# A change to a kernel

A Trainium2 kernel in raw Bass for eight cores. Each change is traced through the code before it is run; then its result is given, and at the end why.

## The inputs

From the reference program:

~~~python
D_MODEL = 2048
BATCH = 2
SEQ = 8192
DEPTH = 1
CHUNK = 64
D_MIX = D_MODEL
CONV_WIDTH = D_MIX // 2
CONV_HEADS = 8
CONV_HEAD_DIM = CONV_WIDTH // CONV_HEADS
CONV_K = 3
POOL_WIDTH = D_MIX - CONV_WIDTH
POOL_WINDOWS = (2, 4, 8, 16)
N_POOL_GROUPS = len(POOL_WINDOWS)
POOL_GROUP_DIM = POOL_WIDTH // N_POOL_GROUPS
IN_PROJ_WIDTH = 3 * CONV_WIDTH + POOL_WIDTH
D_FF = ((8 * D_MODEL // 3 + 255) // 256) * 256
EPS = 1e-6
kernel_name = "hybrid_shortconv_multiscale_pool_block"
def setup_inputs(seed: int = 0) -> dict:
    key = jax.random.key(seed)
    ks = jax.random.split(key, 16)
    L = DEPTH
    def nrm(k, shape, fan_in):
        return jax.random.normal(k, shape, jnp.float32) * (fan_in ** -0.5)
    def gain(k, shape):
        return 1.0 + 0.05 * jax.random.normal(k, shape, jnp.float32)
    return {
        "x": jax.random.normal(ks[0], (BATCH, SEQ, D_MODEL), jnp.float32),
        "ln_mix_pre": gain(ks[1], (L, D_MODEL)),
        "w_in": nrm(ks[2], (L, D_MODEL, IN_PROJ_WIDTH), D_MODEL),
        "conv_w": nrm(ks[3], (L, CONV_K, CONV_WIDTH), CONV_K),
        "pool_w": nrm(ks[4], (L, N_POOL_GROUPS, POOL_GROUP_DIM, POOL_GROUP_DIM), POOL_GROUP_DIM),
        "pool_scale": gain(ks[5], (L, POOL_WIDTH)),
        "w_out": nrm(ks[6], (L, D_MIX, D_MODEL), D_MIX),
        "ln_mix_post": gain(ks[7], (L, D_MODEL)),
        "ln_ffn_pre": gain(ks[8], (L, D_MODEL)),
        "w_gate": nrm(ks[9], (L, D_MODEL, D_FF), D_MODEL),
        "w_up": nrm(ks[10], (L, D_MODEL, D_FF), D_MODEL),
        "w_down": nrm(ks[11], (L, D_FF, D_MODEL), D_FF),
        "ln_ffn_post": gain(ks[12], (L, D_MODEL)),
    }
~~~

## The kernel

This version passes the check below. Parts that the changes do not touch are left out, as marked.

~~~python
import numpy as np
import concourse.bass as bass
import concourse.mybir as mybir
from concourse.bass_utils import run_bass_kernel_spmd
from contextlib import ExitStack
F32 = mybir.dt.float32
BF16 = mybir.dt.bfloat16
AF = mybir.ActivationFunctionType
ALU = mybir.AluOpType
N_CORES = 8
D = 2048
KC = 16
TT = 512
NTILE = 4
TOK = 2048
HALO = 16
DFF = 5632
FC = 44
EPS = 1e-6
NCONST = 160
C_G0, C_G1, C_G2, C_G3, C_CONV, C_PSC, C_INV = 0, 16, 32, 48, 64, 88, 96
STD_P = 3
class Count:
    def __init__(self, sem):
        self.sem, self.n, self.value = sem, 0, {}
    def tick(self, *events):
        self.n += 1
        for ev in events:
            self.value[ev] = self.n
        return 1
    def landed(self, *events):
        self.n += 16
        for ev in events:
            self.value[ev] = self.n
        return 16
    def at(self, *event):
        return self.value[event] if PASS["real"] else 1
    def has(self, *event):
        return event in self.value
PASS = {"real": False}
class Nothing:
    def then_inc(self, sem, n):
        return self
class Queue:
    def __init__(self, engine):
        self.engine, self.past = engine, {}
    def wait_ge(self, sem, value):
        if self.engine is None or self.past.get(sem.name, 0) >= value:
            return
        self.past[sem.name] = value
        self.engine.wait_ge(sem, value)
    def matmul(self, out, **kw):
        return self.engine.matmul(out, **kw) if self.engine is not None else Nothing()
    def activation(self, **kw):
        return self.engine.activation(**kw) if self.engine is not None else Nothing()
    def tensor_tensor(self, **kw):
        return self.engine.tensor_tensor(**kw) if self.engine is not None else Nothing()
    def tensor_scalar(self, **kw):
        return self.engine.tensor_scalar(**kw) if self.engine is not None else Nothing()
    def scalar_tensor_tensor(self, **kw):
        return self.engine.scalar_tensor_tensor(**kw) if self.engine is not None else Nothing()
    def memset(self, ap, value):
        return self.engine.memset(ap, value) if self.engine is not None else Nothing()
    def dma_start(self, **kw):
        return self.engine.dma_start(**kw) if self.engine is not None else Nothing()
class Ring:
    def __init__(self, slots):
        self.slots, self.turn, self.of, self.before, self.holder = list(slots), 0, {}, {}, {}
        self.kept = set()
    def take(self, *key, lo=0, keep=False):
        for _ in range(len(self.slots) + 1):
            if self.turn < lo:
                self.turn = lo
            s = self.slots[self.turn]
            self.turn = (self.turn + 1) % len(self.slots)
            if s not in self.kept:
                break
        else:
            raise RuntimeError("no buffer is free")
        if keep:
            self.kept.add(s)
        self.of[key], self.before[key] = s, self.holder.get(s)
        self.holder[s] = key
        return s
    def give(self, *key):
        self.kept.discard(self.of[key])
    def restart(self):
        self.turn, self.holder, self.kept = 0, {}, set()
def std_plan():
    plan, ns, nx, ng = {}, 0, 0, 0
    for m in range(1, 8 * STD_P + 1):
        st, x1, xg, closed = [], [], [], False
        if m >= 2:
            while ns < KC and 8.6 + 1.45 * ns < 1.73 * m:
                st.append(ns)
                ns += 1
                closed = ns == KC
            while nx < min(KC, ns + 4):
                x1.append(nx)
                nx += 1
            if ns == KC:
                for _ in range(3):
                    if ng < KC:
                        xg.append(ng)
                        ng += 1
        plan[m] = (st, closed, x1, xg)
    assert ns == KC
    return plan, list(range(ng, KC))
STD_PLAN, STD_REST = std_plan()
N_ACC = 3
J0 = 2
SEQ = [(par, j) for par in (0, 1) for j in range(J0)] + [(par, j) for j in range(J0, 8) for par in (0, 1)]
TAIL_PAIRS = [6, 7, 5, 0, 1, 2, 3, 4]
STEP = {pj: s for s, pj in enumerate(SEQ)}
POOLED = [s for s in range(16) if SEQ[s][1] % 2 == 1]
YP_AT = {s: s + 2 if SEQ[s][1] >= J0 or SEQ[s][0] == 1 else s + 1 for s in POOLED}
YP = {n: [s for s in POOLED if YP_AT[s] == n] for n in range(18)}
PST = {n: [s for s in POOLED if YP_AT[s] + 1 == n] for n in range(18)}
GROUPS = [(kind, f) for f in range(STD_P, 22) for kind in ("g", "u")]
NG = len(GROUPS)
CONV_OUT_AT = [3, 4, 5, 7, 8, 9, 11, 12]
N_CONV_GU = 24
STD_F = [list(range(STD_P)), list(range(STD_P - 1, -1, -1))]
HALVES = [[(f, e2) for f in STD_F[par] for e2 in range(2)] for par in range(2)]
def std_unit(p, par, f, z):
    return ("std", p, par if f == 0 else 0, f, z)
def unit_stages():
# ... lines 128 to 140 left out
    slot, before, before_sums, before_isums, turn, holder = {}, {}, [], [], [0, 1, 2, 3, 4], {}
    for st in stages:
# ... lines 143 to 151 left out
        if st[0] in ("std", "gu"):
# ... lines 153 to 158 left out
STAGES, SLOT, BEFORE, BEFORE_SUMS, BEFORE_ISUMS = unit_stages()
PLACE = {st: n for n, st in enumerate(STAGES)}
def build_program():
    nc = bass.Bass("TRN2", target_bir_lowering=False)
    xt = nc.dram_tensor("xt", [NTILE, 128, KC, TT], F32, kind="ExternalInput").ap()
    xhalo_d = nc.dram_tensor("xhalo_d", [128, KC, HALO], F32, kind="ExternalInput").ap()
    consts_d = nc.dram_tensor("consts", [128, NCONST], F32, kind="ExternalInput").ap()
    w_in_d = nc.dram_tensor("wst_in", [16, 128, 4096], F32, kind="ExternalInput").ap()
    pool_w_d = nc.dram_tensor("pool_w", [4, 256, 256], F32, kind="ExternalInput").ap()
    w_out_d = nc.dram_tensor("wst_out", [8, 128, 4096], F32, kind="ExternalInput").ap()
    w_gu_d = nc.dram_tensor("wst_gu", [44, 128, 4096], F32, kind="ExternalInput").ap()
    w_dn_d = nc.dram_tensor("wst_dn", [8, 128, 11264], F32, kind="ExternalInput").ap()
    yT = nc.dram_tensor("yT", [NTILE, 128, KC, TT], F32, kind="ExternalOutput").ap()
    wo_bf = nc.dram_tensor("wo_bf", [8, 128, 4096], BF16, kind="Internal").ap()
    wd_bf = nc.dram_tensor("wd_bf", [8, 128, 11264], BF16, kind="Internal").ap()
    rsd = nc.dram_tensor("rsd", [2, 128, TT], F32, kind="Internal").ap()
    pool_w_v = pool_w_d.rearrange("g (kc p) j -> p g kc j", p=128)
    with ExitStack() as es:
        def sb(name, shape, dt):
            return es.enter_context(nc.sbuf_tensor(name, shape, dt))
        def count(name):
            return Count(es.enter_context(nc.semaphore(name)))
        XG = sb("XG", [128, 56, TT], BF16)
        F0 = sb("F0", [128, FC, TT], BF16)
        F1 = sb("F1", [128, FC, TT], BF16)
        units = [sb(f"unit{i}", [128, 4096], BF16) for i in range(5)]
        Tt = [sb(f"tt{i}", [128, TT], F32) for i in range(10)]
# ... lines 186 to 193 left out
        banks = [es.enter_context(nc.psum_tensor(f"bank{i}", [128, TT], F32)) for i in range(8)]
        mm, ac, dv = count("mm_done"), count("act_done"), count("vec_done")
        unit_in = [count(f"unit_in{i}") for i in range(5)]
        x_in = [[count(f"x{w}_in{i}") for i in range(8)] for w in range(2)]
# ... lines 198 to 212 left out
        def ps(*key):
            return banks[bank_ring.of[key]]
        def sqv(*key):
            i = sq_ring.of.get(key, 0)
            return Tt[7 + i // 2][:].bitcast(BF16)[:, (i % 2) * TT:(i % 2 + 1) * TT]
        def sc(*key):
            return Tt[sc_ring.of.get(key, 4)]
        def gt(*key):
            return Tt[gt_ring.of.get(key, 0)]
        def cst(c):
            return consts[:, c:c + 1]
        def f32v(ap):
            return ap.bitcast(F32).rearrange("p a b -> p (a b)")
        def xg(par, k):
            return XG[:, 16 * par + k, :]
        def mixed(par, k):
            if par == 0:
                return XG[:, 32 + k, :]
            return XG[:, 48 + k, :] if k < 8 else F0[:, k - 8, :]
        def ffv(par, i):
            if par:
                lo = 2 * i if i < 4 else 2 * i + 4
                return f32v(F0[:, lo:lo + 2, :])
            if i < 12:
                return f32v(XG[:, 32 + 2 * i:34 + 2 * i, :])
            return f32v(XG[:, 2 * i:2 * i + 2, :])
        def ffv2(par, n):
            if par == 0:
                t, lo = XG, 32 + 4 * n if n < 6 else 4 * n
            else:
                t, lo = F0, 4 * n if n < 2 else 4 * n + 4
            return t[:, lo:lo + 4, :].bitcast(F32).rearrange("p (k a) b -> p k (a b)", a=2)
        def xs(k, where=0):
            return f32v(F0[:, 12 + 2 * k:14 + 2 * k, :]) if where == 0 else f32v(XG[:, 16 + 2 * k:18 + 2 * k, :])
        def xs2(n, where=0):
            t = F0[:, 12 + 4 * n:16 + 4 * n, :] if where == 0 else XG[:, 16 + 4 * n:20 + 4 * n, :]
            return t.bitcast(F32).rearrange("p (k a) b -> p k (a b)", a=2)
        def x1v(i):
            return f32v(XG[:, 2 * i:2 * i + 2, :])
        def x1v2(n):
            return XG[:, 4 * n:4 * n + 4, :].bitcast(F32).rearrange("p (k a) b -> p k (a b)", a=2)
        def nxb(i):
            return f32v((F0, F1)[i // 2][:, 40 + 2 * (i % 2):42 + 2 * (i % 2), :])
        def mov(i):
            return f32v(F1[:, 2 * i:2 * i + 2, :])
        def wide(i):
            return f32v(F1[:, 32 + 3 * i:35 + 3 * i, :])[:, 0:528]
        def vbuf(par, j):
            return f32v(F0[:, 24:27, :])[:, 0:528] if par == 1 and j >= J0 else wide(1)
        def PL(i):
            return F1[:, 12 + i, :]
        poolw = F0[:, 8:12, :].rearrange("p a b -> p (a b)").rearrange("p (g k n) -> p g k n", g=4, k=2)
        def ffa(par, f):
            return (F0, F1)[par][:, f, :]
        def unit(st):
            return units[SLOT[st]]
        def unit_at(st):
            return unit_in[SLOT[st]]
        def quad(st, n):
            return unit(st)[:, 1024 * n:1024 * n + 1024]
        def SQ(z, n):
            return units[4][:, (2 * z + n) * 1024:(2 * z + n + 1) * 1024]
        def XB(lo):
            return XG[:, lo:lo + 8, :]
        IT1, IT2, IT3 = F0[:, 36:44, :], F1[:, 20:28, :], F0[:, 28:36, :]
        def IT4(lo, hi):
            if hi <= 4:
                return F1[:, 28 + lo:28 + hi, :]
            t = Tt[lo // 2 - 2][:].bitcast(BF16).rearrange("p (k n) -> p k n", n=TT)
            return t[:, lo % 2:lo % 2 + hi - lo, :]
        def csq(i):
            t = Tt[(3, 6)[(i // 2) % 2]][:].bitcast(BF16)
            return t[:, (i % 2) * TT:(i % 2 + 1) * TT]
        def tensor_program(q):
            def bank(*key, keep=False):
                b = bank_ring.take(*key, keep=keep)
                old = bank_ring.before[key]
                if old is not None and ac.has("bank", *old):
                    q.wait_ge(ac.sem, ac.at("bank", *old))
                if old is not None and dv.has("bank", *old):
                    q.wait_ge(dv.sem, dv.at("bank", *old))
                return banks[b]
            def unit_ready(st):
                q.wait_ge(unit_at(st).sem, unit_at(st).at(*st))
            def ones_mm(out, rhs, first, end):
                return q.matmul(out, lhsT=ones[:], rhs=rhs, start=first, stop=end)
            def first_norm(t):
                b = bank("x_stat", t, keep=True)
                for kc in range(KC):
                    src = ac if kc % 2 == 0 else dv
                    q.wait_ge(src.sem, src.at("x_sq", t, kc))
                    ones_mm(b[:], sqv("x_sq", t, kc), kc == 0, kc == KC - 1).then_inc(
                        mm.sem, mm.tick(("x_stat", t, kc), ("sq", "x_sq", t, kc)))
                bank_ring.give("x_stat", t)
            def in_stage(p):
                def cols(s):
                    j = SEQ[s][1]
                    u0, u1 = ("in", p, j, 0), ("in", p, j, 1)
                    return (("C", u0, 0), ("u", u0, 1), ("v", u1, 0), ("B", u1, 1))
                def wv(st, k, col):
                    o = (2 * col + k // 8) * 1024 + (k % 8) * 128
                    return unit(st)[:, o:o + 128]
                def halos(s, keep=False):
                    b = bank("halo", s, keep=keep)
                    q.wait_ge(dv.sem, dv.at("xgh"))
                    for hi, (name, st, col) in enumerate(cols(s)[:3]):
                        unit_ready(st)
                        for k in range(KC):
                            i = q.matmul(b[:, 16 * hi:16 * hi + HALO], lhsT=wv(st, k, col), rhs=xgh[:, k, :],
                                         start=k == 0, stop=k == KC - 1)
                    i.then_inc(mm.sem, mm.tick(("halo", s)))
                def M(s, part):
                    par, j = SEQ[s]
                    if p == 0 and s == 0:
                        if part == 1:
                            return
                        bs = {c[0]: bank("in", p, s, c[0]) for c in cols(s)}
                        for two in (cols(s)[:2], cols(s)[2:]):
                            unit_ready(two[0][1])
                            for k in range(KC):
                                q.wait_ge(dv.sem, dv.at("xg", p, par, k))
                                for name, st, col in two:
                                    i = q.matmul(bs[name][:], lhsT=wv(st, k, col), rhs=xg(par, k), start=k == 0, stop=k == KC - 1)
                                    if k == KC - 1:
                                        i.then_inc(mm.sem, mm.tick(("in", p, s, name)))
                    else:
                        for name, st, col in cols(s)[2 * part:2 * part + 2]:
                            b = bank("in", p, s, name)
                            unit_ready(st)
                            for k in range(KC):
                                q.wait_ge(dv.sem, dv.at("xg", p, par, k))
                                i = q.matmul(b[:], lhsT=wv(st, k, col), rhs=xg(par, k), start=k == 0, stop=k == KC - 1)
                            done = [("in", p, s, name)]
                            if par == 1 and name == "B":
                                done += [("unit", "in", p, j, 0), ("unit", "in", p, j, 1)]
                            i.then_inc(mm.sem, mm.tick(*done))
                    if p == 0 and par == 0 and part == 0:
                        halos(s)
                def stats(s):
                    for x in PST[s]:
                        pool_stats(p, x)
                    if s >= 1:
                        head_stats(p, s - 1)
                    for x in YP[s]:
                        pool_mm(p, x)
                def plain(s, col):
                    par, j = SEQ[s]
                    name, st, c = cols(s)[col]
                    b = bank("in", p, s, name)
                    unit_ready(st)
                    for k in range(KC):
                        i = q.matmul(b[:], lhsT=wv(st, k, c), rhs=xg(par, k), start=k == 0, stop=k == KC - 1)
                    done = [("in", p, s, name)]
                    if par == 1 and name == "B":
                        done.append(("unit", "in", p, j, 1))
                        if j == 7:
                            done.append(("in_done", p, 1))
                    i.then_inc(mm.sem, mm.tick(*done))
# ... lines 371 to 395 left out
                    q.wait_ge(dv.sem, dv.at("ic22", p, j))
                    product(a, quad(st, 3), lambda k: IT4(k, k + 1)[:, 0, :], False, ("in", p, s, "u"), ("unit", "in", p, j, 0))
                    bank_ring.give("ia", p, j)
                    plain(s, 3)
                    if p == 0:
                        bank_ring.give("halo", s)
                for s in range(16):
                    if SEQ[s][1] >= J0:
                        if SEQ[s][0] == 0:
                            seven(s)
                        else:
                            plain(s, 2)
                            stats(s)
                            plain(s, 3)
                        continue
                    M(s, 0)
                    stats(s)
                    if p == 0 and s == 1:
                        first_norm(1)
                    if p == 1 and s == 0:
                        acc_stats("rs3", 0, 1)
                    M(s, 1)
            def head_stats(p, s):
                par, j = SEQ[s]
                b = bank("hst", p, s)
                q.wait_ge(ac.sem, ac.at("y_sq", p, s))
                ones_mm(b[:], sqv("y_sq", p, s), True, True).then_inc(mm.sem, mm.tick(("hst", p, s), ("sq", "y_sq", p, s)))
            def pool_mm(p, s):
                par, j = SEQ[s]
                g = j // 2
                for e2 in range(2):
                    b = bank("yp", p, s, e2)
                    q.wait_ge(dv.sem, dv.at("pl", p, par, j))
                    q.wait_ge(poolw_in.sem, poolw_in.at("poolw", p))
                    for k in range(2):
                        i = q.matmul(b[:], lhsT=poolw[:, g, k, e2 * 128:(e2 + 1) * 128], rhs=PL(4 * par + (2 * g + k) % 4),
                                     start=k == 0, stop=k == 1)
                    i.then_inc(mm.sem, mm.tick(("yp", p, s, e2)))
            def pool_stats(p, s):
                b = bank("pst", p, s)
                for e2 in range(2):
                    q.wait_ge(ac.sem, ac.at("yp_sq", p, s, e2))
                    ones_mm(b[:], sqv("yp_sq", p, s, e2), e2 == 0, e2 == 1).then_inc(
                        mm.sem, mm.tick(("pst", p, s, e2), ("sq", "yp_sq", p, s, e2)))
            def acc_stats(what, p, par):
                b = bank(what, p, par)
                q.wait_ge(dv.sem, dv.at("acc_out", what, p, par))
                ones_mm(b[:], sqv("acc_out", what, p, par), True, True).then_inc(
                    mm.sem, mm.tick((what, p, par), ("sq", "acc_out", what, p, par)))
            def chain_stat(p, par, i):
                b = bank("cst", p, par, keep=True) if i == 0 else ps("cst", p, par)
                q.wait_ge(ac.sem, ac.at("x1_sq", p, par, i))
                ones_mm(b[:], csq(i), i == 0, i == KC - 1).then_inc(mm.sem, mm.tick(("cst", p, par, i)))
                if i == KC - 1:
                    bank_ring.give("cst", p, par)
            def out_tile(p, par):
                def block(i, lo, hi):
                    st = ("out", p, par, i // 2)
                    b = bank("out", p, par, i, keep=hi < KC) if lo == 0 else ps("out", p, par, i)
                    unit_ready(st)
                    w = unit(st)[:, :].rearrange("p (k n) -> p k n", n=256)
                    for k in range(lo, hi):
                        q.wait_ge(dv.sem, dv.at("mixed", p, par, k))
                        inst = q.matmul(b[:], lhsT=w[:, k, (i % 2) * 128:(i % 2 + 1) * 128], rhs=mixed(par, k),
                                        start=k == 0, stop=k == KC - 1)
                    if hi == KC:
                        bank_ring.give("out", p, par, i)
                        inst.then_inc(mm.sem, mm.tick(("out", p, par, i), ("unit", *st)))
# ... lines 464 to 484 left out
            def std_tile(p, par):
                m = 0
                for f in STD_F[par]:
                    for e2 in range(2):
                        for z in range(2):
# ... lines 490 to 492 left out
                            for h in range(2):
# ... lines 494 to 499 left out
                                if par == 0:
# ... lines 501 to 503 left out
                                    for x in STD_PLAN[m][0]:
                                        chain_stat(p, 1, x)
            def product(b, lhs, rhs, first, *done):
                for k in range(8):
                    i = q.matmul(b[:], lhsT=lhs[:, k * 128:(k + 1) * 128], rhs=rhs(k),
                                 start=first and k == 0, stop=k == 7, skip_group_check=not first)
                i.then_inc(mm.sem, mm.tick(*done))
            def xgk(lo):
                return lambda k: XG[:, lo + k, :]
            def gu_fast(p):
                for n in range(NG + 1):
# ... lines 515 to 541 left out
                    if p == 0 and 2 <= n < 34:
                        t, kc = divmod(n - 2, KC)
                        b = bank("nx_stat", t, keep=True) if kc == 0 else ps("nx_stat", t)
                        q.wait_ge(ac.sem, ac.at("nx_sq", t, kc))
                        ones_mm(b[:], sqv("nx_sq", t, kc), kc == 0, kc == KC - 1).then_inc(
                            mm.sem, mm.tick(("nx_stat", t, kc), ("sq", "nx_sq", t, kc)))
                        if kc == KC - 1:
# ... lines 549 to 585 left out
        def scalar_program(q):
            def act(func, out, in_, *done, scale=1.0, bias=0.0):
                if func == AF.Copy:
                    return q.activation(out=out, in_=in_, func=func).then_inc(ac.sem, ac.tick(*done))
                return q.activation(out=out, in_=in_, func=func, scale=scale, bias=bias).then_inc(ac.sem, ac.tick(*done))
            def rsqrt(bank_key, n, out, *done):
                cols = out.shape[1]
                act(AF.Ln, out, ps(*bank_key)[:, 0:cols], ("bank", *bank_key), scale=1.0 / n, bias=EPS)
                q.wait_ge(ac.sem, ac.n)
                act(AF.Exp, out, out, *done, scale=-0.5)
            def sq_take(*key, lo=0):
                sq_ring.take(*key, lo=lo)
                old = sq_ring.before[key]
                if old is not None:
                    src = mm if mm.has("sq", *old) else dv
                    q.wait_ge(src.sem, src.at("sq", *old))
                return sqv(*key)
            def sc_take(*key):
                sc_ring.take(*key)
                old = sc_ring.before[key]
                if old is not None:
                    q.wait_ge(dv.sem, dv.at("sc", *old))
                return sc(*key)
            def gt_take(*key):
                gt_ring.take(*key)
                old = gt_ring.before[key]
                if old is not None:
                    q.wait_ge(dv.sem, dv.at("gt", *old))
                return gt(*key)
            def first_norm(t):
                for kc in range(KC):
                    if kc % 2 == 0:
                        out = sq_take("x_sq", t, kc)
                        q.wait_ge(x_in[0][kc // 2].sem, x_in[0][kc // 2].at("x", t, kc // 2))
                        act(AF.Square, out, xs(kc), ("x_sq", t, kc))
                    else:
                        sq_ring.take("x_sq", t, kc)
                q.wait_ge(mm.sem, mm.at("x_stat", t, KC - 1))
                rsqrt(("x_stat", t), D, Tt[t][:], ("x_rs", t))
            def heads(p, s):
                out = sc_take("head", p, s)
                q.wait_ge(mm.sem, mm.at("hst", p, s))
                rsqrt(("hst", p, s), 128, out[:], ("head", p, s))
            def pool_evac(p, s):
                for e2 in range(2):
                    q.wait_ge(mm.sem, mm.at("yp", p, s, e2))
                    if s > POOLED[0]:
                        q.wait_ge(dv.sem, dv.at("pool", p, POOLED[POOLED.index(s) - 1], e2))
                    act(AF.Copy, mov(4 + e2), ps("yp", p, s, e2)[:], ("yp", p, s, e2))
                    out = sq_take("yp_sq", p, s, e2)
                    act(AF.Square, out, ps("yp", p, s, e2)[:], ("yp_sq", p, s, e2), ("bank", "yp", p, s, e2))
            def pools(p, s):
                out = sc_take("pool", p, s)
                q.wait_ge(mm.sem, mm.at("pst", p, s, 1))
                rsqrt(("pst", p, s), 256, out[:], ("pool_rs", p, s))
            def in_stage(p):
                def folds(s):
                    par, j = SEQ[s]
                    if j >= J0 and par == 0:
                        q.wait_ge(mm.sem, mm.at("iP1", p, j))
                        q.wait_ge(dv.sem, dv.at("cu", p, s - 1))
                        act(AF.Copy, mov(0), ps("ia", p, j)[:], ("is1", p, j))
                        q.wait_ge(mm.sem, mm.at("iP5", p, j))
                        act(AF.Copy, Tt[9][:], ps("ib", p, j)[:], ("is5", p, j))
                        q.wait_ge(mm.sem, mm.at("iP6", p, j))
                        act(AF.Copy, Tt[6][:], ps("ia", p, j)[:], ("ih2", p, j))
# ... lines 652 to 675 left out
                def E1(s):
# ... lines 677 to 681 left out
                    elif s >= 1:
                        q.wait_ge(dv.sem, dv.at("pl", p, *SEQ[3 if s > 3 else s - 1]))
                    if p == 1 and s == 2 * J0 + 1:
                        q.wait_ge(y_out[5].sem, y_out[5].at("y", 0, 1, 5))
# ... lines 686 to 700 left out
                def y_square(s):
                    out = sq_take("y_sq", p, s)
                    q.wait_ge(dv.sem, dv.at("y", p, s))
                    act(AF.Square, out, mov(2 + s % 2), ("y_sq", p, s))
                if p == 1:
                    q.wait_ge(dv.sem, dv.at("xg", 1, 1, KC - 1))
                for s in range(16):
                    if p == 0 and s == 1:
# ... lines 709 to 723 left out
            def acc_rsqrt(what, p, par, out):
                q.wait_ge(mm.sem, mm.at(what, p, par))
                rsqrt((what, p, par), D, out[:], (what, p, par))
            def evac(what, p, par, i, out):
                key = (what, p, par, i)
                q.wait_ge(mm.sem, mm.at(*key))
                if i == 0:
                    act(AF.Square, Tt[2][:], ps(*key)[:], ("e_sq", *key))
                else:
                    sq = sq_take("e_sq", *key)
                    act(AF.Square, sq, ps(*key)[:], ("e_sq", *key))
                act(AF.Copy, out, ps(*key)[:], ("e", *key), ("bank", *key))
                if i == KC - 1:
                    sq_ring.take("acc_out", {"out": "rs1", "dn": "rs3"}[what], p, par)
# ... lines 738 to 752 left out
            def chain_sq(p, par, i):
                if i >= 4:
                    q.wait_ge(mm.sem, mm.at("cst", p, par, i - 4))
                q.wait_ge(dv.sem, dv.at("x1", p, par, i))
                act(AF.Square, csq(i), xs(i, par), ("x1_sq", p, par, i))
            def chain_rsqrt(p, par):
                q.wait_ge(mm.sem, mm.at("cst", p, par, KC - 1))
                rsqrt(("cst", p, par), D, Tt[1][:], ("rs2", p, par))
# ... lines 761 to 780 left out
                def silu(n):
                    f, e2 = HALVES[par][n]
                    if n >= 2:
                        f0, e0 = HALVES[par][n - 2]
                        q.wait_ge(dv.sem, dv.at("ff", p, par, 2 * f0 + e0))
                    elif par == 1:
                        q.wait_ge(dv.sem, dv.at("ff", p, 0, 4 + n))
                    q.wait_ge(mm.sem, mm.at("std", p, par, f, e2, 0))
                    act(AF.Silu, Tt[(4, 9)[n % 2]][:], ps("std", p, par, f, e2, 0)[:], ("silu", p, par, n),
                        ("bank", "std", p, par, f, e2, 0))
# ... lines 791 to 806 left out
                def fin(n, bank_key, idx):
                    if GROUPS[n][0] == "g":
                        act(AF.Silu, gt_take("gsilu", p, n, idx)[:], ps(*bank_key)[:], ("gsilu", p, n, idx), ("bank", *bank_key))
# ... lines 810 to 845 left out
            def evac_dn(p, par, i):
                if i == 0:
                    if par == 0:
                        q.wait_ge(dv.sem, dv.at("ff", p, 0, FC - 1))
                        q.wait_ge(rs_io[1].sem, rs_io[1].at("rs_out", 1))
                    else:
                        q.wait_ge(dv.sem, dv.at("acc_out", "rs3", p, 0))
                evac("dn", p, par, i, ffv(par, i))
            def dn_tile(p, par):
                for c in range(8):
                    if par == 1 and c == 0:
                        acc_rsqrt("rs3", p, 0, Tt[3])
                    if c >= 1:
                        evac_dn(p, par, 2 * c - 2)
                        evac_dn(p, par, 2 * c - 1)
                evac_dn(p, par, 14)
                evac_dn(p, par, 15)
# ... lines 863 to 877 left out
            acc_rsqrt("rs3", 1, 1, Tt[3])
        def vector_program(q):
            def tt(out, in0, in1, op, *done):
                return q.tensor_tensor(out=out, in0=in0, in1=in1, op=op).then_inc(dv.sem, dv.tick(*done))
            def stt(out, in0, scalar, in1, op1, *done):
                return q.scalar_tensor_tensor(out=out, in0=in0, scalar=scalar, in1=in1, op0=ALU.mult, op1=op1).then_inc(
                    dv.sem, dv.tick(*done))
            def own():
                q.wait_ge(dv.sem, dv.n)
            def first_norm(t):
                for kc in range(1, KC, 2):
                    old = sq_ring.before.get(("x_sq", t, kc))
                    if old is not None:
                        src = mm if mm.has("sq", *old) else ac
                        q.wait_ge(src.sem, src.at("sq", *old))
                    q.wait_ge(x_in[0][kc // 2].sem, x_in[0][kc // 2].at("x", t, kc // 2))
                    tt(sqv("x_sq", t, kc), xs(kc), xs(kc), ALU.mult, ("x_sq", t, kc))
                q.wait_ge(ac.sem, ac.at("x_rs", t))
                for kc in range(KC):
                    stt(xg(t, kc), xs(kc), cst(C_G0 + kc), Tt[t][:], ALU.mult, ("xg", 0, t, kc))
            def heads(p, s):
                par, j = SEQ[s]
                q.wait_ge(ac.sem, ac.at("head", p, s))
                q.wait_ge(dv.sem, dv.at("y", p, s))
                tt(mixed(par, j), mov(2 + s % 2), sc("head", p, s)[:], ALU.mult, ("mixed", p, par, j), ("sc", "head", p, s))
            def pools(p, s):
                par, j = SEQ[s]
                q.wait_ge(ac.sem, ac.at("pool_rs", p, s))
                for e2 in range(2):
                    c = j - 1 + e2
                    if p == 1 and par == 1 and c < 8:
                        q.wait_ge(y_out[c // 4].sem, y_out[c // 4].at("y", 0, 1, c // 4))
                    stt(mixed(par, 8 + c), mov(4 + e2), cst(C_PSC + c), sc("pool", p, s)[:], ALU.mult,
                        ("mixed", p, par, 8 + c), ("pool", p, s, e2), ("sc", "pool", p, s))
            def window_sums(p, s):
# ... lines 913 to 941 left out
            def in_stage(p):
                cu, pp = wide(0), mov(1)
                def E0(s):
# ... lines 945 to 957 left out
                    if s >= 1 and 2 * p + SEQ[s - 1][0] < NTILE - 1:
                        q.wait_ge(ac.sem, ac.at("carry_cu", 2 * p + SEQ[s - 1][0], SEQ[s - 1][1]))
                    if s >= 1:
                        q.wait_ge(dv.sem, dv.at("pp", p, s - 1))
# ... lines 962 to 966 left out
                    own()
                    q.tensor_scalar(out=pp, in0=cu[:, 2:2 + TT], scalar1=cst(C_CONV + 16 + j), scalar2=None, op0=ALU.mult).then_inc(
                        dv.sem, dv.tick(("pp0", p, s)))
                    if t > 0:
# ... lines 971 to 975 left out
                def gate(s):
                    q.wait_ge(mm.sem, mm.at("in", p, s, "B"))
                    if s >= 2:
                        q.wait_ge(ac.sem, ac.at("y_sq", p, s - 2))
                    q.wait_ge(dv.sem, dv.at("pp", p, s))
                    if s >= 2:
                        q.wait_ge(dv.sem, dv.at("mixed", p, *SEQ[s - 2]))
                    tt(mov(2 + s % 2), pp, ps("in", p, s, "B")[:], ALU.mult, ("y", p, s), ("bank", "in", p, s, "B"))
                    if SEQ[s][1] < J0:
                        window_sums(p, s)
                def sums_a(j):
                    st, z = ("in", p, j, 0), j % 2
                    q.wait_ge(unit_at(st).sem, unit_at(st).at(*st))
                    if j >= J0 + 2:
                        q.wait_ge(mm.sem, mm.at("iP6", p, j - 2))
                    tt(SQ(z, 0), quad(st, 2), quad(st, 3), ALU.add, ("iS1", p, j))
                    own()
                    tt(SQ(z, 1), SQ(z, 0), quad(st, 0), ALU.subtract, ("iS2", p, j))
# ... lines 994 to 1016 left out
                def operand_sums(s):
                    if s == J0:
                        q.wait_ge(dv.sem, dv.at("xg", p, 1, KC - 1))
                        if p == 1:
                            q.wait_ge(mm.sem, mm.at("dn", 0, 1, KC - 1))
# ... lines 1022 to 1072 left out
            def chain_scale(p, par, i):
                stt(mov(i), mov(i), cst(C_G1 + i), Tt[0][:], ALU.mult, ("ms", p, par, i))
            def chain_start(p, par):
                q.wait_ge(ac.sem, ac.at("rs1", p, par))
                q.wait_ge(ac.sem, ac.at("e", "out", p, par, 0))
                chain_scale(p, par, 0)
            def chain_x1(p, par, i):
                if i + 1 < KC:
                    q.wait_ge(ac.sem, ac.at("e", "out", p, par, i + 1))
                    chain_scale(p, par, i + 1)
                q.wait_ge(x_in[par][i // 2].sem, x_in[par][i // 2].at("x", 2 * p + par, i // 2, "r"))
                q.wait_ge(dv.sem, dv.at("ms", p, par, i))
                tt(xs(i, par), mov(i), xs(i, par), ALU.add, ("x1", p, par, i))
            def chain_xf(p, par, i):
                q.wait_ge(ac.sem, ac.at("rs2", p, par))
                if par == 1:
                    q.wait_ge(x1_out[1][i // 4].sem, x1_out[1][i // 4].at("x1", p, 1, i // 4))
                q.wait_ge(dv.sem, dv.at("x1", p, par, i))
                if par == 1 and i >= 1:
                    q.wait_ge(dv.sem, dv.at("xf", p, 1, i // 2))
                stt(xg(par, i), xs(i, par), cst(C_G2 + i), Tt[1][:], ALU.mult, ("xf", p, par, i))
# ... lines 1094 to 1113 left out
                def gated(n):
                    f, e2 = HALVES[par][n]
                    q.wait_ge(mm.sem, mm.at("std", p, par, f, e2, 1))
                    q.wait_ge(ac.sem, ac.at("silu", p, par, n))
                    tt(ffa(par, 2 * f + e2), ps("std", p, par, f, e2, 1)[:], Tt[(4, 9)[n % 2]][:], ALU.mult,
                       ("ff", p, par, 2 * f + e2), ("std_end", p, par), ("bank", "std", p, par, f, e2, 1))
# ... lines 1120 to 1146 left out
                def sums_a(n):
                    st, z = ("gu", p, n), n % 2
                    q.wait_ge(unit_at(st).sem, unit_at(st).at(*st))
                    if n >= 2:
                        q.wait_ge(mm.sem, mm.at("P6", p, n - 2))
                    tt(SQ(z, 0), quad(st, 2), quad(st, 3), ALU.add, ("S1", p, n))
                    own()
                    tt(SQ(z, 1), SQ(z, 0), quad(st, 0), ALU.subtract, ("S2", p, n))
                    tt(quad(st, 2), quad(st, 0), quad(st, 2), ALU.subtract, ("S3", p, n))
                def sums_b(n):
                    st = ("gu", p, n)
                    q.wait_ge(mm.sem, mm.at("P1", p, n))
                    q.wait_ge(dv.sem, dv.at("S3", p, n))
                    tt(quad(st, 0), quad(st, 1), SQ(n % 2, 1), ALU.subtract, ("S4", p, n))
                def fin(n, bank_key, idx, par, f):
                    if GROUPS[n][0] == "u":
                        q.wait_ge(ac.sem, ac.at("gsilu", p, n - 1, idx))
                        tt(ffa(par, f), ps(*bank_key)[:], gt("gsilu", p, n - 1, idx)[:], ALU.mult, ("ff", p, par, f),
                           ("bank", *bank_key), ("gt", "gsilu", p, n - 1, idx))
# ... lines 1166 to 1204 left out
            def tail_start(p, par):
                q.wait_ge(ac.sem, ac.at("rs3", p, par))
            def tail_scale(p, par, i):
                q.wait_ge(ac.sem, ac.at("e", "dn", p, par, i))
                stt(ffv(par, i), ffv(par, i), cst(C_G3 + i), Tt[3][:], ALU.mult, ("fs", p, par, i))
            def tail_add(i):
                q.wait_ge(dv.sem, dv.at("fs", 1, 1, i))
                q.wait_ge(x1_back[i // 2].sem, x1_back[i // 2].at("x1", i // 2))
                tt(x1v(i), ffv(1, i), x1v(i), ALU.add, ("y", i))
            def next_x(t, n, i):
                q.wait_ge(chunk_in[i].sem, chunk_in[i].at("op", t, n))
                q.wait_ge(rs_io[t].sem, rs_io[t].at("rs_in", t))
                stt(xg(t, n), Tt[i][:], cst(C_G0 + n), Tt[t][:], ALU.mult, ("xg", 1, t, n))
# ... lines 1218 to 1258 left out
        def gpsimd_program(q):
            state = {"load": 0, "conv": 0}
            def load(st):
# ... lines 1262 to 1272 left out
                    src = w_in_d[2 * st[2] + st[3]]
                elif st[0] == "out":
                    src = wo_bf[st[3]]
                    q.wait_ge(CONV_OF("wo", st[3]).sem, CONV_OF("wo", st[3]).at("wo", st[3]))
                elif st[0] == "std":
                    src = w_gu_d[2 * st[3] + st[4]]
                elif st[0] == "gu":
                    src = w_gu_d[2 * STD_P + st[2]]
                else:
                    size = 4096 if st[4] < 2 else 3072
                    src = wd_bf[st[3]][:, st[4] * 4096:st[4] * 4096 + size]
                    for i in range(4):
                        q.wait_ge(CONV_OF("wd", st[3], i).sem, CONV_OF("wd", st[3], i).at("wd", st[3], i))
                if PLACE[st] == 0:
                    q.wait_ge(x_in[0][4].sem, x_in[0][4].at("x", 0, 4))
                elif PLACE[st] < 4:
                    q.wait_ge(x_in[0][6].sem, x_in[0][6].at("x", 0, 6))
                b = 2048 if size == 4096 else 1024
                q.dma_start(out=unit(st)[:, 0:size].rearrange("p (a b) -> p a b", b=b),
                            in_=src.rearrange("p (a b) -> p a b", b=b)).then_inc(unit_in[s].sem, unit_in[s].landed(st))
            def done(*used):
                for st in used:
                    gone.add(st)
                while state["load"] < len(STAGES):
                    st = STAGES[state["load"]]
                    if BEFORE[st] is not None and BEFORE[st] not in gone:
                        return
                    load(st)
                    state["load"] += 1
            def convert(dst, src, *key):
                c = conv[state["conv"] % 4]
                conv_at[key] = state["conv"] % 4
                state["conv"] += 1
                if c.n:
                    q.wait_ge(c.sem, c.n)
                q.dma_start(out=dst, in_=src).then_inc(c.sem, c.landed(key))
            def CONV_OF(*key):
                return conv[conv_at.get(key, 0)]
            def load_pw(p):
                if p == 1:
                    q.wait_ge(mm.sem, mm.at("dn", 0, 0, KC - 1))
                q.dma_start(out=poolw, in_=pool_w_v).then_inc(poolw_in.sem, poolw_in.landed(("poolw", p)))
            def conv_out(u):
                convert(wo_bf[u].rearrange("p (a b) -> p a b", b=2048), w_out_d[u].rearrange("p (a b) -> p a b", b=2048), "wo", u)
            def conv_dn(u):
                c, i = divmod(u, 4)
                convert(wd_bf[c][:, i * 2816:(i + 1) * 2816].rearrange("p (a b) -> p a b", b=1408),
                        w_dn_d[c][:, i * 2816:(i + 1) * 2816].rearrange("p (a b) -> p a b", b=1408), "wd", c, i)
            def add_y(p, par, n):
                q.wait_ge(x1_out[par][n].sem, x1_out[par][n].at("x1", p, par, n))
                q.wait_ge(dv.sem, dv.at("fs", p, par, 2 * n + 1))
                q.dma_start(out=yT[2 * p + par][:, 2 * n:2 * n + 2, :], in_=ffv2(par, n), accum_op=ALU.add).then_inc(
                    y_out[n].sem, y_out[n].landed(("y", p, par, n)))
# ... lines 1326 to 1368 left out
        def sync_program(q):
            def load_x(t, n, where, *ev):
                c = x_in[where][n]
                q.dma_start(out=xs2(n, where), in_=xt[t][:, 2 * n:2 * n + 2, :]).then_inc(c.sem, c.landed(ev))
            def store_x1(p, par, n):
                q.wait_ge(dv.sem, dv.at("x1", p, par, 2 * n + 1))
                c = x1_out[par][n]
                q.dma_start(out=yT[2 * p + par][:, 2 * n:2 * n + 2, :], in_=xs2(n, par)).then_inc(c.sem, c.landed(("x1", p, par, n)))
            def reload_x1(n):
                q.wait_ge(x1_out[1][n].sem, x1_out[1][n].at("x1", 1, 1, n))
                c = x1_back[n]
                q.dma_start(out=x1v2(n), in_=yT[3][:, 2 * n:2 * n + 2, :]).then_inc(c.sem, c.landed(("x1", n)))
            def store_y(n):
                q.wait_ge(dv.sem, dv.at("y", 2 * n + 1))
                q.dma_start(out=yT[3][:, 2 * n:2 * n + 2, :], in_=x1v2(n)).then_inc(y_end[n].sem, y_end[n].landed(("y", n)))
            def load_chunk(t, kc, i, *ev):
                q.dma_start(out=Tt[i][:], in_=xt[t][:, kc, :]).then_inc(chunk_in[i].sem, chunk_in[i].landed(ev))
            q.dma_start(out=consts[:], in_=consts_d).then_inc(consts_in.sem, consts_in.landed(("consts",)))
            q.dma_start(out=xhalo[:], in_=xhalo_d).then_inc(halo_in.sem, halo_in.landed(("halo",)))
            for n in range(8):
                load_x(0, n, 0, "x", 0, n)
            for n in range(8):
                q.wait_ge(dv.sem, dv.at("xg", 0, 0, 2 * n + 1))
                load_x(1, n, 0, "x", 1, n)
            for p in range(2):
                if p == 0:
                    for n in range(3):
                        q.wait_ge(dv.sem, dv.at("xg", 0, 1, 2 * n + 1))
                        load_x(0, n, 0, "x", 0, n, "r")
                else:
                    for n in range(3):
                        q.wait_ge(y_out[n + 2].sem, y_out[n + 2].at("y", 0, 1, n + 2))
                        load_x(2, n, 0, "x", 2, n, "r")
                q.wait_ge(mm.sem, mm.at("in_done", p, 1))
                for n in (4, 5, 6, 7, 3):
                    if n == 3:
                        q.wait_ge(dv.sem, dv.at("pl", p, 1, 7))
                        if p == 0:
                            q.wait_ge(ac.sem, ac.at("carry_v", 1, 7))
# ... lines 1408 to 1417 left out
                if p == 0:
                    q.wait_ge(x1_out[0][7].sem, x1_out[0][7].at("x1", 0, 0, 7))
                    q.wait_ge(dv.sem, dv.at("xf", 0, 0, KC - 1))
                    for n in range(32):
                        if n >= 4:
                            q.wait_ge(ac.sem, ac.at("nx_sq", *divmod(n - 4, KC)))
                        if n == 21:
                            q.wait_ge(ac.sem, ac.at("nx_rs", 0))
                            q.dma_start(out=rsd[0], in_=Tt[7][:]).then_inc(rs_io[0].sem, rs_io[0].landed(("rs_out", 0)))
                        c = next_in[n % 4]
                        q.dma_start(out=nxb(n % 4), in_=xt[2 + n // KC][:, n % KC, :]).then_inc(
                            c.sem, c.landed(("nx", n // KC, n % KC)))
                    q.wait_ge(ac.sem, ac.at("nx_rs", 1))
                    q.dma_start(out=rsd[1], in_=Tt[7][:]).then_inc(rs_io[1].sem, rs_io[1].landed(("rs_out", 1)))
                    q.wait_ge(dv.sem, dv.at("ff", 0, 0, FC - 1))
                    for t in range(2):
                        q.wait_ge(rs_io[t].sem, rs_io[t].at("rs_out", t))
                        q.dma_start(out=Tt[t][:], in_=rsd[t]).then_inc(rs_io[t].sem, rs_io[t].landed(("rs_in", t)))
                    for n in range(KC):
                        if n >= 2:
                            q.wait_ge(dv.sem, dv.at("xg", 1, 0, n - 2))
                        load_chunk(2, n, (6, 9)[n % 2], "op", 0, n)
                if p == 1:
# ... lines 1441 to 1445 left out
                if p == 0:
                    for n in range(KC):
                        q.wait_ge(dv.sem, dv.at("xg", 1, 1, n - 4) if n >= 4 else dv.at("xg", 1, 0, KC - 1))
                        load_chunk(3, n, (4, 5, 6, 9)[n % 4], "op", 1, n)
            for n in range(N_ACC, 8):
# ... lines 1451 to 1469 left out
        def _(e):
            sync_program(Queue(e))
        @block.gpsimd
        def _(e):
            gpsimd_program(Queue(e))
        @block.tensor
        def _(e):
            tensor_program(Queue(e))
        @block.scalar
        def _(e):
            scalar_program(Queue(e))
        @block.vector
        def _(e):
            vector_program(Queue(e))
    return nc
_PROGRAM = None
def _host_layout(x, ln_mix_pre, w_in, conv_w, pool_w, pool_scale, w_out, ln_mix_post,
# ... lines 1487 to 1495 left out
    def stage_major(w, ncol):
        K, N = w.shape
        return np.ascontiguousarray(
            w.reshape(K // 128, 128, N // ncol, ncol).transpose(2, 1, 0, 3).reshape(N // ncol, 128, (K // 128) * ncol))
# ... lines 1500 to 1506 left out
    def pk(v):
        return np.asarray(v, f32).reshape(-1, 128).T
# ... lines 1509 to 1520 left out
        xt = np.ascontiguousarray(
            x[b, q * TOK:(q + 1) * TOK, :].reshape(NTILE, TT, KC, 128).transpose(0, 3, 2, 1))
# ... lines 1523 to 1525 left out
        cst = base.copy()
# ... lines 1527 to 1533 left out
def kernel(x, ln_mix_pre, w_in, conv_w, pool_w, pool_scale, w_out, ln_mix_post,
# ... lines 1535 to 1538 left out
    if _PROGRAM is None:
        _PROGRAM = build_program()
# ... lines 1541 to 1548 left out
~~~

## The check

Each version is built for the chip and then run in the instruction-level simulator with its race detector on. The run must end, and the outputs must be finite and agree with the reference within bounds. A version can fail by a data race, a semaphore race, a deadlock, NaN or inf, wrong values, a read of memory that it has not written, or a refusal by the build. The simulator fills memory that was never written with NaN and refuses most reads of bytes that still belong to an earlier tile.

## Change 1, to the kernel above

~~~diff
--- before.py
+++ after.py
@@ -109,7 +109,7 @@
 STD_PLAN, STD_REST = std_plan()
 N_ACC = 3
 J0 = 2
-SEQ = [(par, j) for par in (0, 1) for j in range(J0)] + [(par, j) for j in range(J0, 8) for par in (0, 1)]
+SEQ = [(par, j) for j in range(8) for par in (0, 1)]
 TAIL_PAIRS = [6, 7, 5, 0, 1, 2, 3, 4]
 STEP = {pj: s for s, pj in enumerate(SEQ)}
 POOLED = [s for s in range(16) if SEQ[s][1] % 2 == 1]
@@ -247,6 +247,12 @@
         def xs2(n, where=0):
             t = F0[:, 12 + 4 * n:16 + 4 * n, :] if where == 0 else XG[:, 16 + 4 * n:20 + 4 * n, :]
             return t.bitcast(F32).rearrange("p (k a) b -> p k (a b)", a=2)
+        def xo(n, blocks):
+            lo = 2 * n
+            t = XG[:, 36 + lo:36 + lo + 2 * blocks, :] if n < 10 else F1[:, lo:lo + 2 * blocks, :]
+            return t.bitcast(F32).rearrange("p (k a) b -> p k (a b)", a=2)
+        def x0(t, k):
+            return xs(k) if t == 0 else xo(k, 1)[:, 0, :]
         def x1v(i):
             return f32v(XG[:, 2 * i:2 * i + 2, :])
         def x1v2(n):
@@ -408,10 +414,10 @@
                             stats(s)
                             plain(s, 3)
                         continue
+                    if p == 0 and s == 1:
+                        first_norm(1)
                     M(s, 0)
                     stats(s)
-                    if p == 0 and s == 1:
-                        first_norm(1)
                     if p == 1 and s == 0:
                         acc_stats("rs3", 0, 1)
                     M(s, 1)
@@ -617,7 +623,7 @@
                     if kc % 2 == 0:
                         out = sq_take("x_sq", t, kc)
                         q.wait_ge(x_in[0][kc // 2].sem, x_in[0][kc // 2].at("x", t, kc // 2))
-                        act(AF.Square, out, xs(kc), ("x_sq", t, kc))
+                        act(AF.Square, out, x0(t, kc), ("x_sq", t, kc))
                     else:
                         sq_ring.take("x_sq", t, kc)
                 q.wait_ge(mm.sem, mm.at("x_stat", t, KC - 1))
@@ -891,10 +897,10 @@
                         src = mm if mm.has("sq", *old) else ac
                         q.wait_ge(src.sem, src.at("sq", *old))
                     q.wait_ge(x_in[0][kc // 2].sem, x_in[0][kc // 2].at("x", t, kc // 2))
-                    tt(sqv("x_sq", t, kc), xs(kc), xs(kc), ALU.mult, ("x_sq", t, kc))
+                    tt(sqv("x_sq", t, kc), x0(t, kc), x0(t, kc), ALU.mult, ("x_sq", t, kc))
                 q.wait_ge(ac.sem, ac.at("x_rs", t))
                 for kc in range(KC):
-                    stt(xg(t, kc), xs(kc), cst(C_G0 + kc), Tt[t][:], ALU.mult, ("xg", 0, t, kc))
+                    stt(xg(t, kc), x0(t, kc), cst(C_G0 + kc), Tt[t][:], ALU.mult, ("xg", 0, t, kc))
             def heads(p, s):
                 par, j = SEQ[s]
                 q.wait_ge(ac.sem, ac.at("head", p, s))
@@ -1285,8 +1291,10 @@
                         q.wait_ge(CONV_OF("wd", st[3], i).sem, CONV_OF("wd", st[3], i).at("wd", st[3], i))
                 if PLACE[st] == 0:
                     q.wait_ge(x_in[0][4].sem, x_in[0][4].at("x", 0, 4))
+                elif PLACE[st] == 1:
+                    q.wait_ge(x_in[0][6].sem, x_in[0][6].at("x", 0, 6))
                 elif PLACE[st] < 4:
-                    q.wait_ge(x_in[0][6].sem, x_in[0][6].at("x", 0, 6))
+                    q.wait_ge(x_in[0][5].sem, x_in[0][5].at("x", 1, 5))
                 b = 2048 if size == 4096 else 1024
                 q.dma_start(out=unit(st)[:, 0:size].rearrange("p (a b) -> p a b", b=b),
                             in_=src.rearrange("p (a b) -> p a b", b=b)).then_inc(unit_in[s].sem, unit_in[s].landed(st))
@@ -1387,9 +1395,11 @@
             q.dma_start(out=xhalo[:], in_=xhalo_d).then_inc(halo_in.sem, halo_in.landed(("halo",)))
             for n in range(8):
                 load_x(0, n, 0, "x", 0, n)
+            first = ("in", 0, 0, 0)
+            q.wait_ge(unit_at(first).sem, unit_at(first).at(*first))
             for n in range(8):
-                q.wait_ge(dv.sem, dv.at("xg", 0, 0, 2 * n + 1))
-                load_x(1, n, 0, "x", 1, n)
+                q.dma_start(out=xo(2 * n, 2), in_=xt[1][:, 2 * n:2 * n + 2, :]).then_inc(
+                    x_in[0][n].sem, x_in[0][n].landed(("x", 1, n)))
             for p in range(2):
                 if p == 0:
                     for n in range(3):
~~~

### Trace

1. The diff, hunk by hunk.
 - `SEQ` becomes (0,0),(1,0),(0,1),(1,1),(0,2)…; `STEP`, `POOLED`, `YP`, `PST` follow from it.
 - `xo` and `x0` are new: token tile 1 lives in XG from slot 36 and in F1 from slot 20, instead of F0.
 - TensorE: `first_norm(1)` moves ahead of `M(1,0)` and `stats(1)`.
 - ScalarE and VectorE `first_norm` read `x0(t, kc)`.
 - GpSimd: the unit at place 1 waits for ("x",0,6); places 2 and 3 wait for ("x",1,5).
 - Sync: the tile-1 loads lose their wait on `xg(0,0,2n+1)`, get one wait on the first unit, write `xo(2n,2)`, and still increment `x_in[0][n]`.

2. `SEQ`. The new odd-j steps are 2, 3, 6, 7, 10, 11, 14, 15. `YP_AT` gives 2→3 (par 0, j=1), 3→5, 6→8, 7→9. The old list gave 1→2, 3→5, 6→8, 7→9. Step 2's pool product falls in `stats(3)`, after step 2's gate can have run. From index 4 the list is unchanged. `YP` and `PST` are in range, with 15→17 as the last. The tables hold together.

3. `xo` shapes. For the loads, n is 0, 2, …, 14. n=0: XG 36..39. n=8: XG 52..55, the last slots of 56. n=10: F1 20..23. n=14: F1 28..31. The reads `xo(k,1)`: k=9 gives XG 54..55, k=10 gives F1 20..21. Load and read agree, and each read operand is [128,512] F32 after the bitcast. No access goes out of bounds.

4. Does anything else use those bytes while tile 1 sits there? `mixed(0,k)` is XG 32+k, so `mixed(0,0)` is XG 32, below 36. `mixed(1,0)` is XG 48, written by `heads` of step 1. Step 1's matmuls wait on `("xg",0,1,k)` up to 15, so every x0 read has ended by then. `mixed(0,8)` (XG 40) comes from step 2, later still. `PL` ends at F1 19, `mov(0..5)` at F1 11, `wide(0)` starts at F1 32. `IT2` and `IT4` are F1 20..31, and `operand_sums` begins with a wait on `("xg", p, 1, KC-1)`. That closes the data side as far as printed lines reach; parts of `operand_sums` are left out.

5. The r reloads into F0 12..23 wait on `xg(0,1,2n+1)`. VectorE made all of `xg(0,0,·)` before, and those waited on `x_rs`, behind ScalarE's squares. No read of tile 0 is still open.

6. Semaphores of the loads. `x_in[0][n]` gets +16 from ("x",0,n), so that event's value is 16; +16 from ("x",1,n), value 32; the r load makes 48. ScalarE waits `x_in[0][kc // 2].at("x", t, kc // 2)`, i.e. ≥16 for t=0, and VectorE does the same.

 Before the change, `q.wait_ge(dv.sem, dv.at("xg", 0, 0, 2 * n + 1))` stood before the second load. That tick follows both engines' waits for 16, because all squares precede `x_rs`. The second increment was ordered behind the first and behind its waits.

7. What orders them now? Only `q.wait_ge(unit_at(first).sem, unit_at(first).at(*first))`. The first unit is loaded after GpSimd waits `x_in[0][4]` at 16. So on Sync the landing of ("x",0,4) is known, and nothing about n = 5, 6, 7. Neither ScalarE nor VectorE is in that chain, so even for n=4 their waits are not ordered against the second increment.

 Trip n=5: ("x",0,5) is issued; the unit lands; ("x",1,5) is issued to the same semaphore. Could the first still be in flight? The Trainium skill's DMA page says completion is not FIFO per issuing engine and that two DMAs in flight on one semaphore let a wait for 16 pass on a mixture of their partial increments. Trip n=7: the same, and ("x",0,7) was issued later than the chunk that gated the unit. GpSimd's place-1 wait on `x_in[0][6]` ≥16 is open in the same way.

 The wait for 16 can therefore be met by increments of either load, and the second increment is unordered with the waits. This is a semaphore race on the semaphores of n = 5, 6 and 7 outright, and on that of n=4 through the other engines' waits.

8. The GpSimd gate. Places 2 and 3 wait for `x_in[0][5]` at 32, issued by Sync after place 0's unit. Place 0 needs only ("x",0,4). No circle arises there.

9. TensorE order against the square ring. `sqv` indexes `Tt[7 + i // 2]` with ten tiles, so the ring has at most six slots. In the passing order TensorE ran `head_stats(p,0)`, which waits `ac.at("y_sq",0,0)`, before `first_norm(1)`. ScalarE's `first_norm(1)` ends by waiting for the last `x_stat` of tile 1. Hence `y_square(0)` had to precede `first_norm(1)` on ScalarE, whose call order is left out but not altered by the diff.

 Does the moved block suit that? After `y_sq(0)` takes a slot, the sixteen takes of `x_sq` wrap over it, and that take waits on `mm.at("sq","y_sq",0,0)`. TensorE ticks it in `stats(1)`, now after all of `first_norm(1)`, which needs that very square. ScalarE or VectorE (for an odd kc) would wait on TensorE and TensorE on it. This is a second fault, inferred through hidden lines, and it would stop the run at step 1.

10. Banks. `first_norm(1)` takes its bank with keep and gives it back before `M(1,0)`; step 0 used four "in" banks and one "halo" bank of eight. The ring has room.

11. Weighing. The race on `x_in[0][n]` belongs to the opening loads, before any projection, and rests mostly on printed lines. The circle in step 9 is met later, in step 1 of the mixing stage, and leans on an inferred order. The race is expected to be reported first, at ScalarE's or VectorE's wait for 16 on a tile-0 chunk; should the detector accept same-queue loads as ordered, the run is expected to hang instead.

Verdict before the run: it fails with a semaphore race (chance of passing: 9 in 100).

### Result

The version failed with a semaphore race.

~~~text
SemaphoreRace: SP (I-62) increments semaphore 113:x0_in5 from 16 to 32 and is not ordered after Activation (I-13640)'s wait for it >= 16, which can be met by SP (I-53) (incremented it to 16) and also by this update: on hardware the wait may pass after either.
~~~

## Trying a fix

Steps 6 and 7 found this race: `x0_in5` is `x_in[0][5]`, I-53 the tile-0 load, I-62 the tile-1 load, and Activation's wait for 16 is `first_norm(0)`'s. Tile 1 needs its own count, `x_in[1][n]`, idle until the reload. Step 9's circle also needs `head_stats(0, 0)` before `first_norm(1)`.

~~~diff
--- before.py
+++ after.py
@@ -416,7 +416,9 @@
                         continue
                     if p == 0 and s == 1:
+                        stats(s)
                         first_norm(1)
                     M(s, 0)
-                    stats(s)
+                    if p == 1 or s != 1:
+                        stats(s)
                     if p == 1 and s == 0:
                         acc_stats("rs3", 0, 1)
@@ -623,5 +625,5 @@
                     if kc % 2 == 0:
                         out = sq_take("x_sq", t, kc)
-                        q.wait_ge(x_in[0][kc // 2].sem, x_in[0][kc // 2].at("x", t, kc // 2))
+                        q.wait_ge(x_in[t][kc // 2].sem, x_in[t][kc // 2].at("x", t, kc // 2))
                         act(AF.Square, out, x0(t, kc), ("x_sq", t, kc))
                     else:
@@ -897,5 +899,5 @@
                         src = mm if mm.has("sq", *old) else ac
                         q.wait_ge(src.sem, src.at("sq", *old))
-                    q.wait_ge(x_in[0][kc // 2].sem, x_in[0][kc // 2].at("x", t, kc // 2))
+                    q.wait_ge(x_in[t][kc // 2].sem, x_in[t][kc // 2].at("x", t, kc // 2))
                     tt(sqv("x_sq", t, kc), x0(t, kc), x0(t, kc), ALU.mult, ("x_sq", t, kc))
                 q.wait_ge(ac.sem, ac.at("x_rs", t))
@@ -1295,5 +1297,5 @@
                     q.wait_ge(x_in[0][6].sem, x_in[0][6].at("x", 0, 6))
                 elif PLACE[st] < 4:
-                    q.wait_ge(x_in[0][5].sem, x_in[0][5].at("x", 1, 5))
+                    q.wait_ge(x_in[1][5].sem, x_in[1][5].at("x", 1, 5))
                 b = 2048 if size == 4096 else 1024
                 q.dma_start(out=unit(st)[:, 0:size].rearrange("p (a b) -> p a b", b=b),
@@ -1400,5 +1402,5 @@
             for n in range(8):
                 q.dma_start(out=xo(2 * n, 2), in_=xt[1][:, 2 * n:2 * n + 2, :]).then_inc(
-                    x_in[0][n].sem, x_in[0][n].landed(("x", 1, n)))
+                    x_in[1][n].sem, x_in[1][n].landed(("x", 1, n)))
             for p in range(2):
                 if p == 0:
~~~

Each opening load now has its own semaphore, and a tile's reload should come only after the waits of `first_norm` on it. `stats(1)` holds just `head_stats(0, 0)`, so the square's slot is freed before the sixteen new takes. Bank takes only change order. The risk lies in left-out lines: a lookup of a tile-1 event on `x_in[0]`, or waits in the second pass that suited the old `SEQ`. That keeps the odds moderate. Chance of passing: 62 in 100.

The patched version passed the check.

The run confirms that the patched version passes, in the simulator and not on a chip. Separate counts cure the race and keep the early loads. The `stats(s)` hunk was not tested alone, and it and the idle state of `x_in[1][n]` before the reload rest partly on left-out lines. "freed before the sixteen new takes" is too strong: only a take that returns to that slot waits for `head_stats(0, 0)`.

## Why change 1 failed

The deciding rule behind the message: an increment must be ordered after a wait that it could help to meet, or after the increments which that wait counted.

The removed line `q.wait_ge(dv.sem, dv.at("xg", 0, 0, 2 * n + 1))` had protected these loads. It placed the second increment after `x_rs`, so after ScalarE's and VectorE's waits for 16.

On a chip, the DMA page says two DMAs in flight on one semaphore let a wait pass on mixed engine increments, and a trn2 test program read stale data. For n=5 nothing printed holds ("x",1,5) until ("x",0,5) has landed, so harm is possible; not run.

The trace in hindsight. The forecast before the first run was right. Steps 6 and 7 decided it, and the message confirms the pair for n=5. Step 7 is wrong about the semaphore of n=4. Sync's wait on the first unit places the second increment of `x_in[0][4]` after ("x",0,4) has landed, so after the increments that the waits for 16 counted. That is safe even though ScalarE's and VectorE's waits are not in the chain; the race is on three semaphores, n = 5, 6 and 7.

Step 2's counts of `YP_AT` hold. Its "`YP` and `PST` are in range" is false for `PST`: `YP_AT[15]` is 17, so step 15 would need entry 18, and `range(18)` ends at 17. That is so before and after the change and plays no part in this failure.

Step 9's circle rested on left-out ScalarE lines. No run settles it: the failing run stopped at the race, and the patched version runs `head_stats(0, 0)` before `first_norm(1)`, so it lacks that order.

Step 4 left parts of `operand_sums` unseen. Its "`IT2` and `IT4` are F1 20..31" holds for `IT4` only up to `hi` 4; beyond that `IT4` lies in `Tt[0]` and `Tt[1]`, where `xo` places nothing.

To carry over. When a load is moved earlier by dropping its wait, check whether that wait also ordered its increment behind other engines' waits for a lower count on the same semaphore, or behind the increments that those waits count. For each such wait one of the two orders must remain; otherwise give the load its own semaphore or restore an order.
